# A change to a kernel

A Trainium2 kernel in raw Bass. Each change is traced through the code before it is run; then its result is given, and at the end why.

## The inputs

From the reference program:

~~~python
D_MODEL = 1024
BATCH = 1
SEQ = 256
DEPTH = 2
GRID_W = 64
CTX_LEN = 256
N_MIXERS = 4
Q_BLOCK = 128
ROPE_BASE = 10000.0
EPS = 1e-6
ADA_CHUNKS = 6
RET_HEADS = 4
RET_DK = D_MODEL // RET_HEADS
RET_DV = 2 * RET_DK
RET_CHUNK = 128
DIFF_HEADS = 8
DIFF_DH = D_MODEL // (2 * DIFF_HEADS)
DIFF_DV = 2 * DIFF_DH
NA_HEADS = 16
NA_DH = D_MODEL // NA_HEADS
NA_WIN_H = 8
NA_WIN_W = 16
MLA_HEADS = 16
MLA_Q_RANK = 256
MLA_KV_RANK = 128
MLA_NOPE = 64
MLA_ROPE = 32
MLA_V = 64
MLA_QK = MLA_NOPE + MLA_ROPE
FFN_HIDDEN = -(-8 * D_MODEL // (3 * 256)) * 256
CHUNK = 64
D_FF = 4096
LN_EPS = 1e-5
NORM_EPS = 1e-6
H_A = 4
DK_A = 128
DV_A = 128
CONV_K = 4
A_QK = H_A * DK_A
A_V = H_A * DV_A
H_B = 4
D_B = 128
B_PREV = 8
REL_CLIP = 128
B_W = H_B * D_B
H_C = 8
HKV_C = 2
G_C = H_C // HKV_C
D_C = 64
WINDOW = 128
C_PREV = WINDOW // CHUNK
C_Q = H_C * D_C
C_KV = HKV_C * D_C
N_BRANCH = 3
IN_SPLITS = (A_QK, A_QK, A_V, H_A, H_A, A_V, B_W, B_W, B_W, C_Q, C_KV, C_KV)
D_IN = sum(IN_SPLITS)
def setup_inputs(seed=0):
    out = dict(first_inputs(seed))
    for name, value in second_inputs(seed + 1).items():
        if name != "x":
            out[name + "_2"] = value
    return out
def setup_inputs(seed=0):
    import zlib
    import numpy as np
    out = dict(_drawn_inputs(seed))
    spreads = {}
    factors = {'ret_norm_g': 8.0,
     'diff_q_norm_g': 8.0,
     'diff_k_norm_g': 8.0,
     'diff_lambda': 8.0,
     'diff_subln_g': 25.116,
     'b_in_2': 8.0,
     'a_log_2': 4.779,
     'gdn_norm_g_2': 44.279,
     'rel_bias_2': 29.55,
     'sinks_2': 30.62,
     'b_gate_2': 8.0}
    for name, (base, spread) in spreads.items():
        noise = np.random.default_rng([zlib.crc32(name.encode()), seed]).standard_normal(out[name].shape)
        drawn = base * np.exp(spread * noise) if base else spread * noise
        out[name] = jnp.asarray(drawn.astype(out[name].dtype))
    for name, factor in factors.items():
        out[name] = (out[name] * factor).astype(out[name].dtype)
    return out
~~~

## The kernel

This version passes the check below. Parts that the changes do not touch are left out, as marked.

~~~python
import math
from contextlib import ExitStack
import numpy as np
import concourse.bass as bass
from concourse import mybir
F32 = mybir.dt.float32
F32R = mybir.dt.float32r
ALU = mybir.AluOpType
ACT = mybir.ActivationFunctionType
AX = mybir.AxisListType.X
P = 128
D = 1024
DC = D // P
T = 256
TT = 2 * T
CTX, LAT = slice(0, T), slice(T, TT)
EPS = 1e-6
LN_EPS = 1e-5
RET_H, RET_VB = 4, 4
# ... lines 20 to 25 left out
RAW, SPLIT = 4, 2
# ... lines 27 to 42 left out
    for name, tiles, groups in phases:
# ... lines 44 to 55 left out
def build(nc, ws, xt, col1, row1, col2, row2, relb, cst, ret_cst, ret_dist, c64, crow, aw, out):
    KB = 1024
    base = -(-nc.sbuf_base // 64) * 64
    def at(name, shape, kb, dtype=F32):
# ... lines 60 to 64 left out
    h_hi = at("h_hi", [P, DC, TT], 64, F32R)
    h_lo = at("h_lo", [P, DC, TT], 80, F32R)
# ... lines 67 to 73 left out
    ident, ones, ones64, rot_ret, rot_diff, swap64 = (cs[:, i, :] for i in range(6))
# ... lines 75 to 94 left out
    QK = at("QK", [P, 16, TT], AR)
    V = at("V", [P, RET_H, 4, TT], AR + 32)
    DM = at("DM", [P, RET_H, 4, T], AR + 64)
    rope_r = at("rope_r", [P, 2, 2, T], AR + 80)
    dist = at("dist", [P, 4, 4, T], AR + 32)
    expd = at("expd", [P, 2, 4, T], AR + 48)
    rtmp = at("rtmp", [P, 2, 2, T], AR + 84)
    att = at("att", [P, 2, 6, T], AR + 84)
    nrm = at("nrm", [P, 2, TT], AR + 96)
# ... lines 104 to 178 left out
    with ExitStack() as ctx:
        ps = ctx.enter_context(nc.psum_tensor("ps", [P, 8, 512], F32))
# ... lines 181 to 187 left out
        (mean_ready, sq_ready, square_sum, std_ready, scaled, normed, lgam_exp, lgam_one,
         lgam_ln, decays_exp, decays_ready, lgam_ready) = map(sem, (
            "mean_ready", "sq_ready", "square_sum", "std_ready", "scaled", "normed",
            "lgam_exp", "lgam_one", "lgam_ln", "decays_exp", "decays_ready", "lgam_ready"))
        (rot_ready, rot_taken, att_ready, att_decayed, ho_ready, ho_var, ho_std, ho_normed, ho_turned, ho_copied,
         ada_taken) = map(sem, (
            "rot_ready", "rot_taken", "att_ready", "att_decayed", "ho_ready", "ho_var", "ho_std", "ho_normed",
            "ho_turned", "ho_copied", "ada_taken"))
# ... lines 196 to 225 left out
        (logit_in, dist_in, lam_in, band_in, mod_scaled, lgam_abs, za_ready, centred) = map(sem, (
            "logit_in", "dist_in", "lam_in", "band_in", "mod_scaled", "lgam_abs", "za_ready",
            "centred"))
        block = ctx.enter_context(nc.Block())
        def tiles(phase, layer, eng, body, first=0, count=None, per=4):
            n0, _, total = PH[phase]
            count = total - first if count is None else count
            turns = count // per
            done = 0
            if turns > 1:
                with eng.Fori(0, turns) as i:
                    for u in range(per):
                        body(i, u, n0 + first + u, i * (per // 4) + layer * (NL // 4))
# ... lines 239 to 250 stand in the diff
            return 2 if r < 12 else r % 2
        def query_cols(q):
            return slice(T + q * P, T + q * P + P) if q < 2 else slice((q - 2) * P, (q - 1) * P)
        def group(phase, layer, g):
            return layer * GL + g + PH[phase][1]
        def raw_slot(s):
# ... lines 257 to 266 left out
        def _(sp):
# ... lines 268 to 277 left out
            sp.dma_start(out, X[:, :, LAT]).then_inc(out_done, 16)
            sp.wait_ge(out_done, 16)
        @block.gpsimd
        def _(pool):
            pool.dma_start(cs[:], cst[:, 0:768].rearrange("p (a b) -> p a b", b=P)).then_inc(consts_in, 16)
            pool.dma_start(lgam[:], row1[:, 0:8]).then_inc(logit_in, 16)
            pool.wait_ge(tile_used, ADA_FIRST - 1 + SPLIT)
# ... lines 285 to 296 stand in the diff
            pool.dma_start(lamv[:], row1[:, 8:264].rearrange("p (a b) -> p a b", b=64)).then_inc(lam_in, 16)
            pool.wait_ge(sums_taken, group("ffn_out1", 0, 2) + 2)
            pool.dma_start(bandB[:], cst[:, 1280:1792].rearrange("p (a b) -> p a b", b=T)).then_inc(band_in, 16)
            pool.dma_start(bandC[:], cst[:, 1792:2304].rearrange("p (a b) -> p a b", b=T)).then_inc(band_in, 16)
            pool.dma_start(m64[:], c64[:, 0:10 * CH].rearrange("p (a b) -> p a b", b=CH)).then_inc(band_in, 16)
            pool.dma_start(mk[:], c64[:, 10 * CH:10 * CH + 2 * P].rearrange("p (a b) -> p a b", b=P)
# ... lines 303 to 317 left out
        def _(pe):
# ... lines 319 to 331 left out
            def wide(phase, layer, rhs_hi, rhs_lo, width, first=0, count=None, ring=False, blocks=None, early=None):
                if width == T and not ring:
                    pe.wait_ge(sums_taken, group(phase, layer, first + 2))
                    pass_wait()
                def body(i, u, s, turn):
                    wait_tile(s, turn)
                    ahead = 1 if width == TT else -1
                    pe.wait_ge(sums_taken, group(phase, layer, i * 4 + first + u + ahead))
                    b = pair(phase, first + u) if width == TT else bank(phase, first + u)
                    o = [ps[:, b + mi, 0:TT] if width == TT else ps[:, b, mi * T:(mi + 1) * T] for mi in range(2)]
                    if blocks is not None and first + u == 0:
                        for c in range(DC):
                            pe.wait_ge(block_ready, blocks + c + 1)
                            pass_wait()
                            for mi in range(2):
                                ins = product(o[mi], mi * DC + c, s, rhs_hi[:, c, :], rhs_lo[:, c, :],
                                              c == 0 and (mi == 0 or width == TT),
                                              c == DC - 1 and (mi == 1 or width == TT))
                    else:
                        for mi in range(2):
                            if mi and early is not None:
                                early(first + u)
                            for c in range(DC):
                                ins = product(o[mi], mi * DC + c, s, rhs_hi[:, c, :], rhs_lo[:, c, :], c == 0, c == DC - 1)
                    ins.then_inc(tile_used, 1)
                tiles(phase, layer, pe, body, first, count, per=4 if early is None else 16)
            def values(phase, layer, x_hi, x_lo, nblk, first, count, after=None):
                def body(i, u, s, turn):
                    wait_tile(s, turn)
                    pe.wait_ge(sums_taken, group(phase, layer, i * 4 + first + u + (1 if nblk == 4 else -1)))
                    b = pair(phase, first + u) if nblk == 4 else bank(phase, first + u)
                    for kb in range(nblk):
                        o = ps[:, b + kb // 2, (kb % 2) * T:(kb % 2 + 1) * T].rearrange("p (a b) -> p a b", b=P)
                        for c in range(DC):
                            tok = slice(kb * P, kb * P + P)
                            ins = product_rows(o, slice(c, 16, DC), s, x_hi[:, c, tok], x_lo[:, c, tok],
                                               c == 0, c == DC - 1)
                    ins.then_inc(tile_used, 1)
                    if after is not None:
                        after(u)
                tiles(phase, layer, pe, body, first, count, per=4 if after is None else 16)
            def deep(phase, layer, rhs_hi, rhs_lo, width, parts, complete, early=None):
                def body(i, u, s, turn):
                    wait_tile(s, turn)
                    q = u % parts
                    if q == 0:
                        pe.wait_ge(sums_taken, group(phase, layer, u // parts + 1))
                    if u == parts - 1:
                        pe.wait_ge(operand_ready, complete)
                        pass_wait()
                    b = pair(phase, u // parts)
                    for mi in range(2):
                        if mi and early is not None:
                            early(u)
                        for c in range(DC):
                            ins = product(ps[:, b + mi, 0:width], mi * DC + c, s, rhs_hi[:, q * DC + c, :],
                                          rhs_lo[:, q * DC + c, :], q == 0 and c == 0, q == parts - 1 and c == DC - 1)
                    ins.then_inc(tile_used, 1)
                tiles(phase, layer, pe, body, per=4 * parts)
            def ffn_out(phase, cols, number, after=None):
                width = cols.stop - cols.start
                pe.wait_ge(sums_taken, group(phase, 0, 2))
                def body(first):
                    def run(i, u, s, turn):
                        wait_tile(s, turn)
                        for ci in range(2):
                            blk = bass.ds(i * 8 + 2 * (u + first) + ci, 1)
                            for m in range(DC):
                                ins = product(ps[:, m, 0:width], ci * DC + m, s, hid_hi[:, blk, cols], hid_lo[:, blk, cols],
                                              first == 0 and ci == 0, False)
                        ins.then_inc(tile_used, 1)
                    return run
                def last(i, u, s, turn):
                    wait_tile(s, turn)
                    for m in range(DC):
# ... lines 407 to 410 left out
                        if after is not None and m >= 3:
                            after(m - 3)
                tiles(phase, 0, pe, body(0), 0, 1)
                tiles(phase, 0, pe, body(1), 1, 8)
                tiles(phase, 0, pe, body(9), 9, 1)
                tiles(phase, 0, pe, last, 10, 1)
# ... lines 417 to 432 left out
            def x_block(c):
                return X[:, c, LAT]
# ... lines 435 to 438 left out
            def layer_norm(q, phase, layer, start=True):
                added_squares(q, T, SQ_LAT, q - 1)
                pe.wait_ge(sums_taken, group(phase, layer, 4) + 2)
                pass_wait()
                block_sums(x_block, (6, 7), start=start).then_inc(mean_ready, 1)
                squares(q, LAT, range(6, DC), SQ_LAT)
# ... lines 445 to 482 left out
            ada_turn(ADA_FIRST - 1, 7)
            pe.wait_ge(mod_ready, ADA_FIRST)
            wide("ret_qkv", 0, h_hi, h_lo, TT, 0, 4, blocks=0)
            pe.wait_ge(operand_ready, 1)
            wide("ret_qkv", 0, h_hi, h_lo, TT, 4, 4)
# ... lines 488 to 503 stand in the diff
                        ins = mm(ps[:, 4 + kb // 2, (kb % 2) * T:(kb % 2 + 1) * T],
                                 QK[:, 8 + 2 * h + c, own * P:own * P + P], QK[:, 2 * h + c, cols],
# ... lines 506 to 539 stand in the diff
            wide("ffn_in0", 0, h_hi, h_lo, TT, 0, 4, blocks=DC)
            pe.wait_ge(operand_ready, 3)
            wide("ffn_in0", 0, h_hi, h_lo, TT, 4)
            pe.wait_ge(operand_ready, 4)
            ffn_out("ffn_out0", slice(0, TT), 0, lambda c: squares(2, slice(0, TT), [c], SQ, 0))
            squares(2, slice(0, TT), range(5, DC), SQ, 0)
            def projection():
                for u in range(20):
# ... lines 548 to 551 left out
                    pe.wait_ge(sums_taken, group("diff_in", 0, u) + 1)
                    b = u % 2
                    if u == 0:
                        for c in range(DC):
                            pe.wait_ge(block_ready, 2 * DC + c + 1)
                            for mi in range(2):
                                ins = product(ps[:, b, mi * T:(mi + 1) * T], mi * DC + c, s, h_hi[:, c, LAT],
                                              h_lo[:, c, LAT], c == 0 and mi == 0, c == DC - 1 and mi == 1)
# ... lines 560 to 562 left out
                    elif k == 0:
                        for mi in range(2):
                            for c in range(DC):
                                ins = product(ps[:, b, mi * T:(mi + 1) * T], mi * DC + c, s, h_hi[:, c, LAT],
                                              h_lo[:, c, LAT], c == 0, c == DC - 1)
# ... lines 568 to 570 left out
                    elif k < 3:
                        if u == 1:
                            pe.wait_ge(operand_ready, 5)
                        for c in range(DC):
                            ins = product(ps[:, b, :], (k - 1) * DC + c, s, h_hi[:, c, :], h_lo[:, c, :],
# ... lines 576 to 579 left out
                    else:
                        for kb in (2 * (k - 3), 2 * (k - 3) + 1):
                            o = ps[:, b, (kb % 2) * T:(kb % 2 + 1) * T].rearrange("p (a b) -> p a b", b=P)
                            for c in range(DC):
                                tok = slice(kb * P, kb * P + P)
                                ins = product_rows(o, slice(c, 16, DC), s, h_hi[:, c, tok], h_lo[:, c, tok],
                                                   c == 0, c == DC - 1)
                                if c == DC - 1 and kb % 2:
# ... lines 588 to 593 left out
            def diff_scores(r):
# ... lines 595 to 597 left out
                elif r > 13:
                    pe.wait_ge(s_exp, r - 1)
                elif r:
# ... lines 601 to 609 left out
            def diff_turn(r):
# ... lines 611 to 613 left out
                elif 12 <= r < 14:
                    pe.wait_ge(sums_taken, group("diff_in", 0, 20) + 2)
                elif r >= 14:
                    pe.wait_ge(s_copied, r - 1)
                for kb in range(4):
                    ins = nc.tensor.transpose(ps[:, turn_bank(r), kb * P:kb * P + P], P1[:, r % 2, kb * P:kb * P + P], ident)
                ins.then_inc(s_turned, 1)
            def diff_values(h):
# ... lines 622 to 626 left out
                for kb in range(4):
                    ins = mm(ps[:, 3, 0:T], V1[:, kb, h * P:h * P + P], PT1[:, h % 2, kb, :],
                             start=kb == 0, stop=kb == 3)
# ... lines 630 to 633 left out
            def qk_sum(w, k):
# ... lines 635 to 637 left out
                elif k == 1 and w:
                    pe.wait_ge(drot_taken, 2 * w - 1)
                elif k == 2:
# ... lines 641 to 647 left out
            def turned_key(w):
                pe.wait_ge(qk_ready, 2 * w + 2)
                pe.wait_ge(qk_sums_taken, 3 * w + 3)
                mm(ps[:, 6, :].rearrange("p (a b) -> p a b", b=T), rot_diff, QK1[:, 4 + 2 * w:6 + 2 * w, LAT],
# ... lines 652 to 710 left out
            with pe.Fori(0, LAYERS2) as layer:
# ... lines 712 to 726 left out
                def key_value(i, u, s, turn):
                    wait_tile(s, turn)
                    pe.wait_ge(sums_taken, group("w_in", layer, 15))
# ... lines 730 to 739 left out
                def rates(i, u, s, turn):
                    wait_tile(s, turn)
                    pe.wait_ge(sums_taken, group("w_in", layer, 16))
# ... lines 743 to 755 left out
                def weights():
                    turn = layer * (NL // 4)
                    for k in range(12):
                        s = PH["w_gate"][0] + k
                        b = low_bank("w_gate", k)
                        for j in range(2 * DC):
                            if j == 0:
                                wait_tile(s, turn)
                                pe.wait_ge(sums_taken, group("w_gate", layer, k + (1 if k else 2)))
# ... lines 765 to 770 left out
                    for u in range(4):
                        s = PH["w_br"][0] + u
                        br = u // 2 + 1
                        for j in range(16):
                            if j == 0:
                                wait_tile(s, turn)
                            if j % 8 == 0:
                                pe.wait_ge(sums_taken, group("w_br", layer, 2 * u + j // 8 + 1))
# ... lines 779 to 958 left out
                def branch(i, u, s, turn):
                    wait_tile(s, turn)
                    for half in range(2):
                        g = 2 * (u + 4) + half
                        pe.wait_ge(sums_taken, group("w_br", layer, g + 1))
# ... lines 964 to 970 left out
                tiles("w_br", layer, pe, branch, 4, 2)
                have(4)
                def mixer_sums(u):
                    if u == 2:
                        centre(layer * 3 + 5)
                    elif u == 3:
                        pe.wait_ge(sums_taken, group("w_out", layer, 3) + 2)
                        pass_wait()
                        block_sums(x_block, (4, 5), stop=False)
                wide("w_out", layer, m_hi, m_lo, T, early=mixer_sums)
                layer_norm(layer * 3 + 5, "w_out", layer, False)
                wide("ff2_in", layer, l_hi, l_lo, T, 0, 4, blocks=layer * 3 * DC + 6 * DC)
                have(5)
                wide("ff2_in", layer, l_hi, l_lo, T, 4, ring=True)
# ... lines 985 to 987 left out
        def _(act):
            fn = nc.scalar.activation
            def split_hi(s, turn):
                act.wait_ge(raw_full[raw_slot(s)], turn * 16 + 16 * (s // 4 + 1))
                act.wait_ge(tile_used, turn * 4 + s + 1)
                nc.scalar.copy(w_hi[:, s % SPLIT], raw[:, raw_slot(s)]).then_inc(hi_done, 1)
            def only_split(phase, layer, first=0, count=None, per=4):
                tiles(phase, layer, act, lambda i, u, s, turn: split_hi(s + SPLIT, turn), first, count, per)
# ... lines 996 to 1010 left out
            def scales(q, cols, gains, hi, sq=None):
                for c in range(DC):
                    act.wait_ge(scaled, q * DC + c + 1)
                    v = X[:, c, cols] if sq is None else sq[:, c, 0:cols.stop - cols.start]
                    for part, (gain, shift) in gains(c):
                        fn(v[:, part], v[:, part], ACT.Identity, bias=shift, scale=gain)
# ... lines 1017 to 1023 left out
            def layer_norm(q, phase, layer, gains):
                s, turn = PH[phase][0] + PH[phase][2] - 1 + SPLIT, layer * (NL // 4)
                next_hi(q, s, turn, 0)
                act.wait_ge(sums_taken, group(phase, layer, 4) + 2)
                squares(q, LAT, range(6, DC), SQ_LAT)
# ... lines 1029 to 1033 left out
                scales(q, LAT, gains, l_hi)
            def ada_gains(layer, which, parts):
                def of(c):
                    return [(part, (mod[:, layer, 8 * (which + 1) + c, j:j + 1], mod[:, layer, 8 * which + c, j:j + 1]))
                            for part, j in parts]
# ... lines 1039 to 1044 left out
            def swiglu(phase, layer, dst, width, number):
                def body(i, u, s, turn):
                    if width == T:
                        split_hi(s + SPLIT, turn)
                    b = pair(phase, u) if width == TT else bank(phase, u)
                    act.wait_ge(tile_used, turn * 4 + s + 1 + SPLIT)
                    act.wait_ge(sums_taken, group(phase, layer, i * 4 + u + 1))
                    fn(dst[:, u % 2, 0:width], ps[:, b, 0:width], ACT.Silu).then_inc(silu_ready, 1)
                    if width == TT:
                        split_hi(s + SPLIT, turn)
                        next_aT((FFN_IN_ADA + FFN_OUT_ADA)[u + 1])
                tiles(phase, layer, act, body, per=4 if width == T else 32)
            both = [(CTX, 0), (LAT, 1)]
# ... lines 1058 to 1081 left out
            for c in range(DC):
                act.wait_ge(scaled, c + 1)
                for part, (gain, shift) in ada_gains(0, 0, both)(c):
                    ins = fn(SQ[:, c, part], SQ[:, c, part], ACT.Identity, bias=shift, scale=gain)
                if c % 2:
                    ins.then_inc(shifted, 1)
                else:
                    act.drain()
                    nc.scalar.copy(h_hi[:, c, :], SQ[:, c, :]).then_inc(normed, 2)
# ... lines 1091 to 1093 left out
            def next_aT(many):
                for _ in range(many):
                    n = next(aT_count)
                    if n >= 2:
                        act.wait_ge(aT_used, n - 1)
                    act.dma_start(aT[:, n % 2], aw[n]).then_inc(aT_full[n % 2], 16)
            act.wait_ge(c_rows_in, 16)
            fn(c_rows[:], c_rows[:], ACT.Silu).then_inc(c_rows_ready, 1)
            logs_and_exps()
            next_aT(2)
            act.wait_ge(lgam_abs, 1)
# ... lines 1105 to 1110 stand in the diff
                h = u // 2
                if u == 1:
                    act.wait_ge(lgam_ready, 1)
                    act.wait_ge(dist_in, 16)
                if u % 2 == 1:
                    if h:
                        act.wait_ge(decays_ready, h)
                    for d in range(2):
# ... lines 1119 to 1131 stand in the diff
                    rstd = softx[:, j % 2, 8:9]
                    fn(rstd, softx[:, j % 2, 7:8], ACT.Ln, bias=eps_col[:, 0:1])
                    act.drain()
                    fn(rstd, rstd, ACT.Exp, scale=-0.5).then_inc(ho_std, 1)
                if j >= 2:
                    head_copy(j - 2)
            next_aT(RET_G_ADA[0])
            def gate_silu(i, u, s, turn):
                b = pair("ret_g", u)
                act.wait_ge(tile_used, turn * 4 + s + 1 + SPLIT)
                act.wait_ge(sums_taken, group("ret_g", 0, i * 4 + u + 2))
                fn(gs[:], ps[:, b:b + 2, :], ACT.Silu).then_inc(silu_ready, 1)
                split_hi(s + SPLIT, turn)
# ... lines 1145 to 1155 stand in the diff
            only_split("ret_out", 0, 6, 1)
            last = PH["ret_out"][0] + 7 + SPLIT
            next_hi(1, last, 0, 0)
            act.wait_ge(sums_taken, group("ret_out", 0, 4) + 2)
            squares(1, slice(0, TT), range(6, DC), SQ_RET)
            next_hi(1, last, 0, 1)
            rms_root(1, TT)
            act.wait_ge(mod_scaled, 2)
            scales(1, slice(0, TT), ada_gains(0, 3, both), h_hi, SQ_RET)
            next_aT(FFN_IN_ADA[0])
            swiglu("ffn_in0", 0, fs, TT, 8)
            logs_and_exps()
            tiles("ffn_out0", 0, act, split_ada("ffn_out0", FFN_OUT_ADA), 0, 10, per=16)
# ... lines 1169 to 1176 left out
            scales(2, slice(0, TT), ada_gains(1, 0, both), h_hi, SQ)
            logs_and_exps()
            def qk_square(w, k):
                act.wait_ge(sums_taken, group("diff_in", 0, 5 * w + k + 1) + 2)
# ... lines 1181 to 1205 left out
            def diff_split(n):
                split_hi(PH["diff_in"][0] + n, 0)
# ... lines 1208 to 1251 left out
            only_split("diff_out", 0, 0, 3)
            act.wait_ge(sums_taken, group("diff_out", 0, 3) + 2)
            squares(3, LAT, range(6), SQ_LAT)
            last = PH["diff_out"][0] + 3 + SPLIT
            next_hi(3, last, 0, 0)
            act.wait_ge(sums_taken, group("diff_out", 0, 4) + 2)
            squares(3, LAT, range(6, DC), SQ_LAT)
# ... lines 1259 to 1261 left out
            scales(3, LAT, ada_gains(1, 3, [(slice(0, T), 1)]), h_hi[:, :, LAT], SQ_LAT)
            swiglu("ffn_in1", 0, fs, T, 30)
            only_split("ffn_out1", 0, 0, 10)
            for c in range(DC):
                act.wait_ge(x_ready, DC + c + 1)
                nc.scalar.copy(l_hi[:, c, :], X[:, c, LAT]).then_inc(first_hi, 1)
            only_split("ffn_out1", 0, 10, 1)
            with act.Fori(0, LAYERS2) as layer:
                swiglu("ff1_in", layer, gs2, T, 52)
                def ff_out(phase, n):
                    q = layer * 3 + n
                    logs_and_exps()
                    only_split(phase, layer, 0, 13)
                    act.wait_ge(centred, q - 3)
                    squares(q, LAT, range(6), SQ_LAT)
                    only_split(phase, layer, 13, 2)
# ... lines 1278 to 1280 left out
                def in_split(i, u, s, turn):
# ... lines 1282 to 1286 left out
                    else:
                        split_hi(s + SPLIT, turn)
# ... lines 1289 to 1291 left out
                    elif u == 13:
# ... lines 1293 to 1296 left out
                    elif u == 16:
# ... lines 1298 to 1304 left out
                def gate_out(k, function):
# ... lines 1306 to 1308 left out
                    act.wait_ge(sums_taken, group("w_gate", layer, k + 2))
# ... lines 1310 to 1376 left out
                act.wait_ge(sums_taken, group("w_out", layer, 3) + 2)
# ... lines 1378 to 1383 left out
        def _(dve):
            tt, ts, stt, copy = (nc.vector.tensor_tensor, nc.vector.tensor_scalar, nc.vector.scalar_tensor_tensor,
# ... lines 1386 to 1391 left out
            def ada_halves(many):
                for _ in range(many):
# ... lines 1394 to 1402 left out
                    if n % 16 == 15:
# ... lines 1404 to 1408 left out
                        if (l, b) in ((0, 47), (1, 15), (1, 47)):
                            scale = mod[:, l, b - 15:b - 7, :] if b == 47 else mod[:, l, b - 7:b + 1, :]
                            ts(scale, scale, 1.0, None, ALU.add).then_inc(mod_scaled, 1)
            def each(phase, layer, take, first=0, count=None, per=4, split_first=False, ada=None):
                def body(i, u, s, turn):
                    if split_first:
                        split_lo(s + SPLIT, turn)
                    dve.wait_ge(tile_used, turn * 4 + s + 1 + SPLIT)
                    take(i, u)
                    if not split_first:
                        split_lo(s + SPLIT, turn)
                    if ada is not None:
                        ada_halves(ada[u])
                tiles(phase, layer, dve, body, first, count, per if ada is None else 32)
# ... lines 1423 to 1436 left out
            def lo_part(q, c, lo, hi, v):
                dve.wait_ge(normed, q * DC + c + 1)
                tt(lo[:, c, :], v, hi[:, c, :].bitcast(F32), ALU.subtract).then_inc(block_ready, 1)
# ... lines 1440 to 1456 left out
            def add_blocks(known):
                ins = tt(SQ_LAT[:, 6:8, :], X[:, 0:2, LAT], X[:, 2:4, LAT], ALU.add)
                if known == 6:
                    dve.drain()
                    ins = tt(SQ_LAT[:, 6:8, :], SQ_LAT[:, 6:8, :], X[:, 4:6, LAT], ALU.add)
                ins.then_inc(x_added, 1)
            def centre(q, known):
                dve.wait_ge(mean_ready, 2 * q - 7)
                ts(rr[:, 0:T], ps[:, 4, 0:T], 1.0 / (known * P), None, ALU.mult)
                dve.drain()
                tt(X[:, :, LAT], X[:, :, LAT], rr[:, 0:T].unsqueeze(1).to_broadcast([P, DC, T]), ALU.subtract
                   ).then_inc(centred, 1)
                dve.drain()
            def layer_norm(q, phase, layer):
# ... lines 1471 to 1474 left out
                ts(off, ps[:, 4, 0:T], 1.0 / D, None, ALU.mult)
# ... lines 1476 to 1479 left out
                stt(dev, ps[:, 5, 0:T], 1.0 / D, dev, ALU.mult, ALU.subtract).then_inc(ln_var, 1)
                def less(c):
                    tt(X[:, c, LAT], X[:, c, LAT], off, ALU.subtract)
# ... lines 1483 to 1486 left out
                for c in range(DC + 2):
                    if c < DC:
                        if c:
                            dve.drain()
                        tt(X[:, c, LAT], X[:, c, LAT], dev, ALU.mult).then_inc(scaled, 1)
                    if c + 2 < DC:
                        less(c + 2)
                    if c >= 2:
                        lo_part(q, c - 2, l_lo, l_hi, X[:, c - 2, LAT])
                    if c == 5:
                        dve.wait_ge(hi_done, turn * 4 + s + 1)
                        tt(w_lo[:, raw_slot(s), 8:16], raw[:, raw_slot(s), 8:16],
                           w_hi[:, s % SPLIT, 8:16].bitcast(F32), ALU.subtract).then_inc(lo_done, 1)
                dve.drain()
                copy(small[:, 15:16], small[:, 14:15]).then_inc(operand_ready, 1)
            def swiglu(phase, layer, gates, prods, hi, lo, width, number, ada=None):
# ... lines 1503 to 1511 left out
                each(phase, layer, take, split_first=width == T, ada=ada)
# ... lines 1513 to 1525 left out
            tt(parts_sum[:], ident[0:4, 0:2], ident[0:4, 2:4], ALU.add).then_inc(tables_ready, 1)
# ... lines 1527 to 1534 left out
            def one_more(*chunks):
                dve.drain()
                for l, w in chunks:
                    ins = ts(mod[:, l, 8 * w:8 * w + 8, :], mod[:, l, 8 * w:8 * w + 8, :], 1.0, None, ALU.add)
                ins.then_inc(mod_scaled, 1)
            def ada_lo(t, count):
                dve.wait_ge(hi_done, t + 1)
                tt(w_lo[:, raw_slot(t)], raw[:, raw_slot(t)], w_hi[:, t % SPLIT].bitcast(F32), ALU.subtract
# ... lines 1543 to 1545 left out
            def first_parts(c):
                if c % 2:
                    dve.wait_ge(shifted, c // 2 + 1)
                    copy(h_hi[:, c, :], SQ[:, c, :])
# ... lines 1550 to 1552 left out
                tt(h_lo[:, c, :], SQ[:, c, :], h_hi[:, c, :].bitcast(F32), ALU.subtract).then_inc(block_ready, 1)
            for t in range(ADA_FIRST):
# ... lines 1555 to 1557 left out
                elif t == 6:
# ... lines 1559 to 1565 left out
                elif t == 4:
                    one_more((0, 1))
                elif t == 6:
# ... lines 1569 to 1590 left out
            ts(rr[:, 0:8], small[:, 0:8], 1.0, None, ALU.add).then_inc(lgam_one, 1)
            dve.wait_ge(lgam_ln, 1)
            ts(rr[:, 8:16], rr[:, 0:8], -1.0, 1e-30, ALU.add, ALU.max)
            dve.drain()
            nc.vector.reciprocal(rr[:, 8:16], rr[:, 8:16])
            dve.drain()
            tt(rr[:, 8:16], rr[:, 8:16], small[:, 0:8], ALU.mult)
            dve.drain()
            tt(small[:, 8:16], small[:, 8:16], rr[:, 8:16], ALU.mult)
            dve.drain()
            stt(lgam[:], lgam[:], 0.0, small[:, 8:16], ALU.min, ALU.subtract).then_inc(lgam_ready, 1)
# ... lines 1602 to 1647 stand in the diff
                for mi in range(2):
                    blk = i * 8 + 2 * u + mi
                    own = i * 4 + 2 * (u // 2) + 8 * (u % 2) + mi
                    stt(gp[:, mi:mi + 1, :], QK[:, bass.ds(own, 1), :], cols1[:, bass.ds(blk + C_RETG, 1)],
                        gs[:, mi:mi + 1, :], ALU.mult, ALU.mult)
                dve.drain()
                two = bass.ds(i * 4 + 2 * (u // 2) + 8 * (u % 2), 2)
                halves(y_hi[:, two, :], y_lo[:, two, :], gp[:]).then_inc(sums_taken, 1)
            each("ret_g", 0, take_g, ada=RET_G_ADA)
            dve.drain()
            copy(small[:, 15:16], small[:, 14:15]).then_inc(operand_ready, 1)
            def add_gated(layer, which, m, sums, parts):
                for part, cols, j in parts:
                    ins = stt(X[:, m, cols], sums[:, part], mod[:, layer, 8 * which + m, j:j + 1], X[:, m, cols],
                              ALU.mult, ALU.add)
                return ins
            both = [(CTX, CTX, 0), (LAT, LAT, 1)]
            lat = [(slice(0, T), LAT, 1)]
# ... lines 1666 to 1671 left out
            each("ret_out", 0, take_ret_out, 0, 7, ada=RET_OUT_ADA)
# ... lines 1673 to 1678 left out
            norm(1, slice(0, TT), h_hi[:], h_lo[:], SQ_RET)
            swiglu("ffn_in0", 0, fs, fs, hid_hi, hid_lo, TT, 8, FFN_IN_ADA)
            def ffn_out(phase, layer, number, parts, ada=None):
                each(phase, 0, lambda i, u: None, 0, 10, ada=ada)
# ... lines 1683 to 1696 left out
            norm(2, slice(0, TT), h_hi[:], h_lo[:], SQ)
# ... lines 1698 to 1711 left out
            def qk_mean(w, k):
                dve.wait_ge(qk_sums, 3 * w + k + 1)
                ts(R1[:, k], ps[:, 6 + k % 2, :], 1.0 / 64, EPS, ALU.mult, ALU.add).then_inc(qk_sums_taken, 1)
            def qk_scale(w, keys):
                dve.wait_ge(qk_std, 2 * w + keys + 1)
                some = slice(4 + 2 * w, 6 + 2 * w) if keys else slice(w, w + 1)
                gain = C_DKG if keys else C_DQG
                stt(QK1[:, some], QK1[:, some], cols1[:, gain:gain + 1], R1[:, 1:3] if keys else R1[:, 0:1],
                    ALU.mult, ALU.mult).then_inc(qk_ready, 1)
            def qk_rotate(w, keys):
                dve.wait_ge(drot_ready, 2 * w + keys + 1)
                x = QK1[:, 4 + 2 * w:6 + 2 * w, LAT] if keys else QK1[:, w, :].rearrange("p (a b) -> p a b", b=T)
                cos, sin = (rope_d[:, j].unsqueeze(1).to_broadcast([P, 2, T]) for j in range(2))
                rotate(x, ps[:, 7 - keys, :].rearrange("p (a b) -> p a b", b=T), cos, sin, dtmp).then_inc(drot_taken, 1)
            def diff_max(r):
# ... lines 1727 to 1730 left out
                ts(softx[:, r % 2, 2:4], softx[:, r % 2, 0:2], -0.125, None, ALU.mult).then_inc(s_max, 1)
            def diff_prob(r):
                dve.wait_ge(s_exp, r + 1)
                sx = softx[:, r % 2]
                nc.vector.reciprocal(sx[:, 6:8], sx[:, 4:6])
                dve.drain()
                tt(sx[:, 7:8], sx[:, 7:8], lam[:, 2:3], ALU.mult)
                if r >= 2:
                    dve.wait_ge(s_turned, r - 1)
                ts(P1[:, r % 2], E1[:, r % 2, 0], sx[:, 6:7], None, ALU.mult)
                dve.drain()
                stt(P1[:, r % 2], E1[:, r % 2, 1], sx[:, 7:8], P1[:, r % 2], ALU.mult, ALU.add).then_inc(s_prob, 1)
# ... lines 1743 to 1745 left out
            def head_var(g):
                dve.wait_ge(so_sum, g + 1)
                ts(RO1[:], ps[:, 3, :].rearrange("p (a b) -> p a b", b=T), 1.0 / P, EPS, ALU.mult, ALU.add
# ... lines 1749 to 1757 left out
            def lambdas():
# ... lines 1759 to 1762 left out
                ts(lam[:, 3:4], cols1[:, C_SUB:C_SUB + 1], 1.0 - LAMBDA_INIT, None, ALU.mult)
# ... lines 1764 to 1839 left out
            def first_lo(c):
                dve.wait_ge(first_hi, c + 1)
                tt(l_lo[:, c, :], X[:, c, LAT], l_hi[:, c, :].bitcast(F32), ALU.subtract).then_inc(block_ready, 1)
# ... lines 1843 to 1848 left out
            with dve.Fori(0, LAYERS2) as layer:
# ... lines 1850 to 1938 left out
                def in_tile(i, u, s, turn):
# ... lines 1940 to 1942 left out
                    elif u == 15:
                        dve.wait_ge(hi_done, turn * 4 + n + 1)
                        tt(w_lo[:, raw_slot(n), 0:DC, 0:8], raw[:, raw_slot(n), 0:DC, 0:8],
                           w_hi[:, n % SPLIT, 0:DC, 0:8].bitcast(F32), ALU.subtract).then_inc(lo_done, 1)
# ... lines 1947 to 1964 left out
                def soft_max(r):
# ... lines 1966 to 1968 left out
                    sx = softx[:, r % 2]
# ... lines 1970 to 1987 left out
                def soft_prob(r):
                    dve.wait_ge(b_exp, layer * 12 + r + 1)
                    sx = softx[:, r % 2]
# ... lines 1991 to 2016 left out
                def rates_mid():
                    dve.wait_ge(g_exp, layer + 1)
                    ts(bt[:, 4], bt[:, 2], 1.0, None, ALU.add).then_inc(g_mid, 1)
# ... lines 2020 to 2082 left out
                ts(DT[:], DT[:], 0.0, None, ALU.min).then_inc(gd_diff, 1)
# ... lines 2084 to 2091 left out
                def part(t, g):
# ... lines 2093 to 2120 left out
                def early_branch(k):
                    if k == 0:
                        dve.wait_ge(gates_ready, layer + 1)
                        dve.wait_ge(sums_taken, group("w_gate", layer, 12) + 2)
# ... lines 2125 to 2129 left out
                for lv in range(1, 6):
                    for g in range(2):
                        dve.wait_ge(inv_p, layer * 12 + lv * 2 + g + 1)
                        copy(part(Pm, g), sums_part(4 + 3 * g)).then_inc(inv_pc, 1)
# ... lines 2134 to 2146 left out
                    for g in range(2):
# ... lines 2148 to 2152 left out
                        else:
                            tt(TU[:, g, 1], TU[:, g, 1], sums_part(5 + g, T), ALU.subtract).then_inc(inv_next, 1)
# ... lines 2155 to 2163 left out
                for n in range(4):
# ... lines 2165 to 2170 left out
                    if n < 3:
                        for h in (0, 2, 1, 3):
                            new = ps[:, 6 + h // 2, (h % 2) * P:(h % 2) * P + P]
                            to = Sst[:, (n + 1) % 2, h, :]
# ... lines 2175 to 2252 left out
def constants():
    i = np.arange(P)
    ident = np.eye(P)
# ... lines 2256 to 2291 left out
    dist = np.stack([fwd, bwd, m_f, m_b], 1).astype(np.float32)
# ... lines 2293 to 2302 left out
def kernel(**inp):
# ... lines 2304 to 2307 left out
    ada = blocks1024(a["ada_w"][0])
# ... lines 2309 to 2360 left out
    cst, rope, dist, c64 = constants()
# ... lines 2362 to 2372 left out
~~~

## The check

Each version is built for the chip and then run in the instruction-level simulator with its race detector on. The run must end, and the outputs must be finite and agree with the reference within bounds. A version can fail by a data race, a semaphore race, a deadlock, NaN or inf, wrong values, a read of memory that it has not written, or a refusal by the build. The simulator fills memory that was never written with NaN and refuses most reads of bytes that still belong to an earlier tile. The race detector takes semaphore waits and drains, with what follows from them, as order. Queue order serves between TensorE's matmuls and transposes, except in the row-tile case below; on another engine it does not order a compute instruction's write after an earlier compute instruction's read, whatever the distance. It also counts as data races, when nothing orders them, two engines on one PSUM bank and 32-partition quadrant, reads included; two matmuls from different row tiles of one tiling mode into one bank and quadrant; and two Pool instructions in which different Q7 cores both read or both write the same 16 partitions, the cores being counted from each operand's start partition. A wait on an engine's compute instruction covers its earlier compute instructions. Most reads of SBUF or PSUM bytes last written under another tensor's name are refused, padding included.

## Change 1, to the kernel above

~~~diff
--- before.py
+++ after.py
@@ -239,12 +239,12 @@
                 done = turns * per
             for u in range(done, count):
                 body(0, u, n0 + first + u, layer * (NL // 4))
-        RET_QKV_ADA = [0] + [2] * 8 + [0] * 7
+        RET_QKV_ADA = [0, 2, 1, 2, 1, 2, 1, 2, 1, 1, 1, 1, 1, 0, 0, 0]
         RET_G_ADA = [1] * 8
         RET_OUT_ADA = [1, 1, 1, 1, 2, 1, 1, 0]
         FFN_IN_ADA = [2, 1] * 11
         FFN_OUT_ADA = [2, 2, 2, 2, 2, 2, 2, 1, 0, 0, 0]
-        HO_BANK = [0, 1, 3]
+        HO_BANK = [0, 1, 3] * 4 + [4, 5, 6, 4]
         def score_bank(r):
             return 4 if r < 13 else 4 + 2 * (r % 2)
         def turn_bank(r):
@@ -285,12 +285,6 @@
             pool.dma_start(c_rows[:], crow.rearrange("p (a b) -> p a b", b=D)).then_inc(c_rows_in, 16)
             pool.dma_start(dist[:], ret_dist).then_inc(dist_in, 16)
             pool.dma_start(rope_r[:], ret_cst).then_inc(tables_in, 16)
-            for h in range(RET_H):
-                pool.wait_ge(decays_exp, 2 * h + 2)
-                pool.wait_ge(dist_in, 16)
-                nc.gpsimd.tensor_tensor(expd[:], expd[:], dist[:, 2:4], ALU.mult)
-                pool.drain()
-                nc.gpsimd.tensor_tensor(DM[:, h], expd[:, 0], expd[:, 1], ALU.add).then_inc(decays_ready, 1)
             pool.wait_ge(sums_taken, group("ffn_out0", 0, 2) + 2)
             pool.wait_ge(aT_used, len(ADA_HALVES))
             pool.dma_start(rope_d[:], cst[:, 768:1280].rearrange("p (a b) -> p a b", b=T)).then_inc(tables_in, 16)
@@ -488,16 +482,15 @@
             def rotated(r):
                 if r == 0:
                     pe.wait_ge(sums_taken, group("ret_qkv", 0, 8) + 2)
-                elif r >= 4:
+                if r >= 4:
                     pe.wait_ge(rot_taken, r - 3)
                 mm(ps[:, 4 + r % 4, :].rearrange("p (a b) -> p a b", b=T), rot_ret, QK[:, 2 * r:2 * r + 2, LAT],
                    start=True, stop=True).then_inc(rot_ready, 1)
-            values("ret_qkv", 0, h_hi, h_lo, 4, 8, 8, after=rotated)
-            pe.wait_ge(sums_taken, group("ret_qkv", 0, 16) + 2)
-            pe.wait_ge(rot_taken, 8)
             def ret_scores(h, part):
                 if part == 0 and h:
                     pe.wait_ge(att_decayed, h)
+                elif part == 0:
+                    pe.wait_ge(rot_taken, 8)
                 for kb in range(3 * part, 3 * part + 3):
                     own, cols = (kb, LAT) if kb < 4 else (kb - 4, CTX)
                     for c in range(2):
@@ -506,34 +499,40 @@
                                  start=c == 0, stop=c == 1)
                 if part:
                     ins.then_inc(att_ready, 1)
+            def beside_value(u):
+                if u < 4:
+                    rotated(2 * u)
+                    rotated(2 * u + 1)
+                elif u == 5:
+                    ret_scores(0, 0)
+                    ret_scores(0, 1)
+            values("ret_qkv", 0, h_hi, h_lo, 4, 8, 8, after=beside_value)
+            pe.wait_ge(sums_taken, group("ret_qkv", 0, 16) + 2)
             def head_turned(j):
                 pe.wait_ge(ho_normed, j + 1)
                 if j:
                     pe.wait_ge(ho_copied, j)
                 for b in range(4):
-                    ins = nc.tensor.transpose(ps[:, 2, b * P:b * P + P], nrm[:, j % 2, b * P:b * P + P], ident)
+                    ins = nc.tensor.transpose(ps[:, 2 if j < 12 else 7, b * P:b * P + P], nrm[:, j % 2, b * P:b * P + P], ident)
                 ins.then_inc(ho_turned, 1)
-            ret_scores(0, 0)
-            ret_scores(0, 1)
-            for j in range(18):
+            for j in range(16):
                 h, q = j // 4, j % 4
-                if j < 16:
-                    if q == 0:
-                        pe.wait_ge(att_decayed, h + 1)
-                    if j >= 3:
-                        pe.wait_ge(ho_normed, j - 2)
-                    keys = [(kb, kb) for kb in range(4)] if q < 2 else [(kb, 4 + kb) for kb in range(2)]
-                    for n, (kb, ka) in enumerate(keys):
-                        ins = mm(ps[:, HO_BANK[j % 3], :], att[:, h % 2, ka, (q % 2) * P:(q % 2) * P + P], V[:, h, kb, :],
-                                 start=n == 0, stop=n == len(keys) - 1)
-                    ins.then_inc(ho_ready, 1)
+                if q == 0:
+                    pe.wait_ge(att_decayed, h + 1)
+                if 3 <= j < 12 or j == 15:
+                    pe.wait_ge(ho_normed, j - 2)
+                keys = [(kb, kb) for kb in range(4)] if q < 2 else [(kb, 4 + kb) for kb in range(2)]
+                for n, (kb, ka) in enumerate(keys):
+                    ins = mm(ps[:, HO_BANK[j], :], att[:, h % 2, ka, (q % 2) * P:(q % 2) * P + P], V[:, h, kb, :],
+                             start=n == 0, stop=n == len(keys) - 1)
+                ins.then_inc(ho_ready, 1)
                 if j >= 2:
                     head_turned(j - 2)
                 if q == 1 and h < 3:
                     ret_scores(h + 1, 0)
                     ret_scores(h + 1, 1)
-            pe.wait_ge(ho_copied, 16)
-            wide("ret_g", 0, h_hi, h_lo, TT)
+            pe.wait_ge(ho_copied, 12)
+            wide("ret_g", 0, h_hi, h_lo, TT, early=lambda u: (head_turned(14), head_turned(15)) if u == 0 else None)
             deep("ret_out", 0, y_hi, y_lo, TT, 2, 2)
             added_squares(1, TT, SQ_RET, 1)
             squares(1, slice(0, TT), range(6, DC), SQ_RET)
@@ -1105,6 +1104,11 @@
             fn(small[:, 0:8], small[:, 0:8], ACT.Exp).then_inc(lgam_exp, 1)
             act.wait_ge(lgam_one, 1)
             fn(small[:, 8:16], rr[:, 0:8], ACT.Ln).then_inc(lgam_ln, 1)
+            def split_ada(phase, plan):
+                def body(i, u, s, turn):
+                    split_hi(s + SPLIT, turn)
+                    next_aT(plan[u + 1])
+                return body
             def ret_decays(i, u, s, turn):
                 split_hi(s + SPLIT, turn)
                 next_aT(RET_QKV_ADA[u + 1] if u else 0)
@@ -1119,13 +1123,13 @@
                         fn(expd[:, d], dist[:, d], ACT.Exp, scale=lgam[:, 4 * d + h:4 * d + h + 1]
                            ).then_inc(decays_exp, 1)
             tiles("ret_qkv", 0, act, ret_decays, 0, 2 * RET_H, per=2 * RET_H)
-            only_split("ret_qkv", 0, 2 * RET_H)
+            tiles("ret_qkv", 0, act, split_ada("ret_qkv", RET_QKV_ADA[8:] + [0]), 2 * RET_H, per=16)
             logs_and_exps()
             def head_copy(j):
                 h, q = j // 4, j % 4
                 act.wait_ge(ho_turned, j + 1)
                 to = QK[:].rearrange("p (x y) t -> p x y t", x=2)[:, :, 2 * h:2 * h + 2, query_cols(q)]
-                nc.scalar.copy(to, ps[:, 2, :].rearrange("p (x y c) -> p x y c", x=2, y=2)).then_inc(ho_copied, 1)
+                nc.scalar.copy(to, ps[:, 2 if j < 12 else 7, :].rearrange("p (x y c) -> p x y c", x=2, y=2)).then_inc(ho_copied, 1)
             for j in range(18):
                 if j < 16:
                     act.wait_ge(ho_var, j + 1)
@@ -1145,11 +1149,6 @@
                 next_aT((RET_G_ADA + RET_OUT_ADA)[u + 1])
             tiles("ret_g", 0, act, gate_silu, per=16)
             logs_and_exps()
-            def split_ada(phase, plan):
-                def body(i, u, s, turn):
-                    split_hi(s + SPLIT, turn)
-                    next_aT(plan[u + 1])
-                return body
             tiles("ret_out", 0, act, split_ada("ret_out", RET_OUT_ADA), 0, 6, per=16)
             act.wait_ge(sums_taken, group("ret_out", 0, 3) + 2)
             squares(1, slice(0, TT), range(6), SQ_RET)
@@ -1602,46 +1601,59 @@
             def take_qk(i, u):
                 b = pair("ret_qkv", u)
                 copy(QK[:, bass.ds(i * 8 + 2 * u, 2), :], ps[:, b:b + 2, :]).then_inc(sums_taken, 1)
+            def make_decays(h):
+                dve.wait_ge(dist_in, 16)
+                dve.wait_ge(decays_exp, 2 * h + 2)
+                tt(expd[:, :, 2:4], expd[:, :, 2:4], dist[:, 2:4, 2:4], ALU.mult)
+                dve.drain()
+                tt(DM[:, h], expd[:, 0], expd[:, 1], ALU.add).then_inc(decays_ready, 1)
+            def take_qk_decays(i, u):
+                take_qk(i, u)
+                if u and u % 2 == 0:
+                    make_decays(u // 2 - 1)
             def take_v(i, u):
                 b = pair("ret_qkv", u)
                 dst = V[:, bass.ds(i * 2 + u // 2, 1), :, (u % 2) * T:(u % 2 + 1) * T]
                 copy(dst.rearrange("p a b c -> p (a b) c"), ps[:, b:b + 2, :].rearrange("p b (a c) -> p (b a) c", c=T)
                      ).then_inc(sums_taken, 1)
-            each("ret_qkv", 0, take_qk, 0, 8, ada=RET_QKV_ADA)
+            each("ret_qkv", 0, take_qk_decays, 0, 8, ada=RET_QKV_ADA)
+            make_decays(3)
             def rotate(x, sums, cos, sin, tmp):
                 tt(tmp[:, 0], x, cos, ALU.mult)
                 tt(tmp[:, 1], sums, sin, ALU.mult)
                 dve.drain()
                 return tt(x, tmp[:, 0], tmp[:, 1], ALU.add)
-            dve.wait_ge(decays_ready, RET_H)
             dve.wait_ge(tables_in, 16)
-            def take_v_rotate(i, u):
-                take_v(i, u)
-                dve.wait_ge(rot_ready, u + 1)
-                rotate(QK[:, 2 * u:2 * u + 2, LAT], ps[:, 4 + u % 4, :].rearrange("p (a b) -> p a b", b=T),
-                       rope_r[:, 0], rope_r[:, 1], rtmp).then_inc(rot_taken, 1)
-                dve.drain()
-            each("ret_qkv", 0, take_v_rotate, 8, 8, ada=RET_QKV_ADA[8:])
             def decays(h):
                 dve.wait_ge(att_ready, h + 1)
                 stt(att[:, h % 2, 0:4, :], ps[:, 4:6, :].rearrange("p b (a c) -> p (b a) c", c=T), 0.0625, DM[:, h],
                     ALU.mult, ALU.mult)
                 stt(att[:, h % 2, 4:6, :], ps[:, 6, :].rearrange("p (a c) -> p a c", c=T), 0.0625, DM[:, h, 2:4],
                     ALU.mult, ALU.mult).then_inc(att_decayed, 1)
-            decays(0)
+            def take_v_rotate(i, u):
+                take_v(i, u)
+                if u < 4:
+                    for r in (2 * u, 2 * u + 1):
+                        dve.wait_ge(rot_ready, r + 1)
+                        rotate(QK[:, 2 * r:2 * r + 2, LAT], ps[:, 4 + r % 4, :].rearrange("p (a b) -> p a b", b=T),
+                               rope_r[:, 0], rope_r[:, 1], rtmp).then_inc(rot_taken, 1)
+                        dve.drain()
+                elif u == 6:
+                    decays(0)
+            each("ret_qkv", 0, take_v_rotate, 8, 8, ada=RET_QKV_ADA[8:])
             for j in range(16):
                 h, q = j // 4, j % 4
                 if q == 2 and h < 3:
                     decays(h + 1)
                 dve.wait_ge(ho_ready, j + 1)
                 sx = softx[:, j % 2]
-                nc.vector.bn_stats(sx[:, 0:6], ps[:, HO_BANK[j % 3], :])
+                nc.vector.bn_stats(sx[:, 0:6], ps[:, HO_BANK[j], :])
                 dve.drain()
                 nc.vector.bn_aggr(sx[:, 6:8], sx[:, 0:6]).then_inc(ho_var, 1)
                 dve.wait_ge(ho_std, j + 1)
                 if j >= 2:
                     dve.wait_ge(ho_turned, j - 1)
-                ts(nrm[:, j % 2], ps[:, HO_BANK[j % 3], :], sx[:, 6:7], sx[:, 8:9], ALU.subtract, ALU.mult).then_inc(ho_normed, 1)
+                ts(nrm[:, j % 2], ps[:, HO_BANK[j], :], sx[:, 6:7], sx[:, 8:9], ALU.subtract, ALU.mult).then_inc(ho_normed, 1)
             dve.wait_ge(ho_copied, 16)
             def take_g(i, u):
                 dve.wait_ge(silu_ready, i * 4 + u + 1)
~~~

### Trace

1. Hunks in order.
 - Plans: `RET_QKV_ADA` is respread; `HO_BANK` grows to 16 entries.
 - Pool: the mask multiply and the `DM` add are removed, with their waits on `decays_exp` and `dist_in`.
 - PE: rotations run two per value tile; `ret_scores(0, ·)` moves beside value tile 5. The head loop has 16 trips with tail banks 4, 5, 6, 4 and turn bank 7. The last two turns go inside `ret_g` tile 0.
 - ACT: `split_ada` is defined earlier and used for the second half of `ret_qkv`; `head_copy` reads bank 7 from j = 12.
 - DVE: `make_decays` is new, its mask multiply over `expd[:, :, 2:4]` only; rotations in `take_v_rotate` run two per value tile, and `decays(0)` moves into it; `HO_BANK[j]` is used.

2. Do the ada counts agree? Old: 8 × 2 = 16. New: 0+2+1+2+1+2+1+2 = 11, then 1×5 = 5, so 16. ACT loads two first (entry 1), entry u+1 at u = 1..7, then `RET_QKV_ADA[8:] + [0]` gives entries 9..15 and 0. Every `plan[u + 1]` index is at most 8 in a list of 9. Loads and uses pair up.

3. Can the ada ring and the decays lock ACT against DVE? ACT at u = 1 does `split_hi`, then load n = 2 needing `aT_used` 1. DVE at u = 1 takes the tile, splits lo from a `hi_done` that ACT gave before that wait, then uses two halves. ACT proceeds to the exps, giving `decays_exp` 2. DVE at u = 2 runs `make_decays(0)`, which needs exactly 2. ACT at u = 3 loads n = 5 needing 4, and DVE reaches 5 in its u = 3; ACT then waits `decays_ready` 1, given in DVE's u = 2. At u = 7 ACT waits 3, given at DVE's u = 6; `make_decays(3)` after the loop waits 8. In general the load needs S(u+1)−2, at most S(u). No cycle.

4. Is `make_decays` ordered? ACT writes `expd`, DVE waits `2 * h + 2`, multiplies in place, drains, adds into `DM[:, h]` and increments `decays_ready`; ACT overwrites `expd` only after `decays_ready >= h`. Dist is covered by `dist_in`. All operands are SBUF fp32, legal on VectorE, and every operand starts at the same partition.

5. V overlaps `dist` (AR+32..48) and `expd` (AR+48..56). ACT's last reads of `dist` are covered by `decays_exp` 8. DVE's reads of `dist` end before the drain inside `make_decays(3)`. The final add reads `expd` with no drain after it; does `take_v` overwrite it? Value tiles 0 to 3 write heads 0 and 1, AR+32..48. `expd` lies under head 2, first written at u = 4, after the drains inside eight rotations. Ordered.

6. Is leaving blocks 0:2 unmasked the same arithmetic? Earlier all four blocks were multiplied by `dist[:, 2:4]`. Blocks 0 and 1 are context keys for latent queries, and context–context uses `DM[:, h, 2:4]`, which is still masked. Equality needs m_f and m_b to be one over blocks 0:2. Their construction is in the left-out lines before `np.stack([fwd, bwd, m_f, m_b], 1)`, so the printed lines neither confirm nor refute it. This stays as an open risk.

7. Rotations. `group(…, 8) + 2` stands before r = 0, so all QK tiles are taken. After tile 0: r = 0, 1 in banks 4, 5; tile 1: banks 6, 7; tile 2: r = 4 waits `rot_taken` 1, r = 5 waits 2; tile 3: r = 7 waits 4. DVE at u = 0 takes V, then waits `rot_ready` 1 and 2, already issued by PE after tile 0. At u = 1 it reaches 4. PE tile 2 needs `split_lo` from DVE's u = 0, which needs only r = 0, 1. No circular wait, and each bank is rewritten only after its reader.

8. Scores beside value tile 5: part 0 waits `rot_taken` 8, given in DVE's u = 3. Banks 4 to 6 are then free. `att_ready` 1 follows before tile 6; DVE's `decays(0)` at u = 6 waits for it after tile 6. `att` (AR+84..96) covers `rtmp` (AR+84..88), whose last reader r = 7 is drained at u = 3. `DM[:, 0]` has several drains behind it. The ada halves end at index 12, that is u = 4, before `att` is written; the scratch they use is in left-out lines.

9. Head banks. j = 0..2 use 0, 1, 3 after `group(…, 16) + 2`; j = 3..11 wait `ho_normed` j−2, the previous user of bank j % 3. j = 12 takes bank 4: `att_decayed` 4 is waited at q = 0, and `decays(3)` was the reader of banks 4, 5 and 6. So 12, 13, 14 are covered without a `ho_normed` wait. j = 15 returns to bank 4 and waits `ho_normed` 13, which counts j = 12. Sound.

10. Turn bank 7: its last reader was rotation 7. `head_turned(12)` also waits `ho_copied` 12, and each later turn waits for the copy before it. ACT reads the same bank index by the same test `j < 12`.

11. Entering `ret_g`: `ho_copied` 12 implies turns and norms for j ≤ 11, so banks 0 to 3 are idle; j = 12..15 live on 4 to 7. The PSUM page of the Trainium skill counts collisions by bank and quadrant, and these banks differ. `pair` is printed only by use; its waits pace two bank pairs, and scores and rotations already sat beside them on 4 to 7.

12. Deadlock at the tail? PE loop j = 15 issues `head_turned(13)`. DVE j = 14 needs `ho_turned` 13, from PE's j = 14; DVE j = 15 needs 14, from PE's j = 15. `ret_g` tile 0's weights were split at `ret_qkv` tile 6, so PE reaches `early` at mi = 1. `head_turned(14)` needs `ho_normed` 15 and `ho_copied` 14; `head_turned(15)` needs 16 and 15. ACT copies 14 and 15 wait for these turns inside `ret_g` tile 0, not for its `tile_used`. DVE's `ho_copied` 16 is then met, and ACT's `gate_silu` comes after its own copies. No cycle.

13. Does `gs` or other `ret_g` scratch hit `nrm` early? ACT's first `gs` write follows `tile_used` of tile 0, after both turns, and `take_g` follows `ho_copied` 16. With `early` set, per = 16 unrolls eight tiles; groups u+1 equal the looped numbers. The transposes go to bank 7, apart from the open sums.

14. Removed Pool block: Pool's next wait is on `sums_taken`, unaffected. The old DVE wait on `decays_ready` is replaced by DVE's own order with drains and by `decays_exp` 8.

15. Weighing: no race, cycle or illegal operand follows from the printed lines. The riskiest new access is j = 12..15 writing banks 4 to 6, closed by `pe.wait_ge(att_decayed, h + 1)` and the `j == 15` wait. The remaining doubt is the unprinted mask over blocks 0:2, which would show as wrong values. The forecast is a pass.

Verdict before the run: it passes the check (chance of passing: 80 in 100).

### Result

The version passed the check. It also gave the right result on a Trainium2 chip.

## Why change 1 passed

A near version deadlocked:

~~~text
DeadlockException: Deadlock detected!
simulate(): machine quiescent with 6 timeline(s) still parked — deadlock:
  Core 0: DVE waits for ACT, ACT waits for PE, PE waits for DVE.
  The program has branches, so an instruction said to be still to come may never run.
  Core 0: DVE is stuck at I-13794 (Drain, just before kernel.py:1399): aT_full0 (Sem234) is 96 and must be >= 112. ACT I-11722 (DMACopy, kernel.py:1098) would add 16, but comes 75 instructions after I-11604, where ACT is stuck; 31 more instructions would add to it.
[cut]
~~~

From that version to this one:

~~~diff
--- before.py
+++ after.py
@@ -1105,4 +1105,9 @@
             act.wait_ge(lgam_one, 1)
             fn(small[:, 8:16], rr[:, 0:8], ACT.Ln).then_inc(lgam_ln, 1)
+            def split_ada(phase, plan):
+                def body(i, u, s, turn):
+                    split_hi(s + SPLIT, turn)
+                    next_aT(plan[u + 1])
+                return body
             def ret_decays(i, u, s, turn):
                 split_hi(s + SPLIT, turn)
@@ -1119,5 +1124,5 @@
                            ).then_inc(decays_exp, 1)
             tiles("ret_qkv", 0, act, ret_decays, 0, 2 * RET_H, per=2 * RET_H)
-            only_split("ret_qkv", 0, 2 * RET_H)
+            tiles("ret_qkv", 0, act, split_ada("ret_qkv", RET_QKV_ADA[8:] + [0]), 2 * RET_H, per=16)
             logs_and_exps()
             def head_copy(j):
@@ -1145,9 +1150,4 @@
             tiles("ret_g", 0, act, gate_silu, per=16)
             logs_and_exps()
-            def split_ada(phase, plan):
-                def body(i, u, s, turn):
-                    split_hi(s + SPLIT, turn)
-                    next_aT(plan[u + 1])
-                return body
             tiles("ret_out", 0, act, split_ada("ret_out", RET_OUT_ADA), 0, 6, per=16)
             act.wait_ge(sums_taken, group("ret_out", 0, 3) + 2)
~~~

The likeliest break is the respread `RET_QKV_ADA`. DVE consumes entries 0 to 15, and every half it uses must already have been sent by ACT.

In the first eight tiles ACT sends 2 halves ahead, then entries 2 to 8: 1+2+1+2+1+2+1 = 10, so halves 0 to 11. DVE uses 11 there (0+2+1+2+1+2+1+2) and half 11 at value tile 0. Value tile 1 needs half 12.

The version that passed sends it through `tiles("ret_qkv", 0, act, split_ada("ret_qkv", RET_QKV_ADA[8:] + [0]), 2 * RET_H, per=16)`, whose first trip uses `plan[1]`, entry 9. This needs `split_ada` defined before the call.

The near version had `only_split` there, which sends nothing. Six halves on slot 0 give 6 × 16 = 96, and half 12 is the seventh, 112: exactly the message's `aT_full0` values. The next load stood beyond the head loop, which needs PE, which needs DVE. Which waits held ACT and PE is likely a matter of later tiles; the message does not name them.

In the kernel before, `[0] + [2] * 8 + [0] * 7` put 2+14 = 16 halves into the first eight tiles, so `only_split` sufficed.

The rule comes from the code and the message: an in-order engine must issue a load before its consumer's wait can block that engine.

The trace in hindsight. Step 2 decided it: it counted 16 uses and found ACT giving "entries 9..15 and 0" in the second half, the very sends the near version lacked. Step 3 walked single trips only to u = 7, but its general bound, "the load needs S(u+1)−2, at most S(u)", holds for half 12 too, given the sends that step 2 found.

Step 12 has one wrong index, without effect: "split at `ret_qkv` tile 6". It is value tile 6, `ret_qkv` tile 14, since `split_hi(s + SPLIT, turn)` reaches two tiles on.

Steps 6, 8 and 11 leaned on left-out lines: the masks, the ada scratch and `pair`. The pass and the chip run show values within bounds with blocks 0:2 unmasked, which settles step 6's doubt for this check. The simulator's pass reported no race on the scratch or bank pairs.

To carry over. When a plan list that paces loads on one engine and uses on another is respread over more trips, recount on each trip that the sender's loop over those trips issues each load before the user needs it.
